# A change to a kernel

A Trainium2 kernel in Tile for eight cores. Each change is traced through the code before it is run; then its result is given, and at the end why.

## The inputs

From the reference program:

~~~python
D_MODEL = 1024
BATCH = 1
SEQ = 256
DEPTH = 2
D_MIX = D_MODEL
NSA_HEADS = 8
NSA_KV_GROUPS = 2
NSA_HEAD_DIM = 64
NSA_REP = NSA_HEADS // NSA_KV_GROUPS
CMP_BLOCK = 32
CMP_STRIDE = 16
CMP_HIDDEN = 128
SEL_BLOCK = 64
SEL_TOPN = 16
WINDOW = 512
Q_BLOCK = 128
HG_HEADS = 4
HG_DK = 128
HG_DV = 128
HG_CHUNK = 64
D_FF = 2816
ROPE_THETA = 10000.0
EPS = 1e-6
NEG = -1e30
NSA_Q_COLS = NSA_HEADS * NSA_HEAD_DIM
NSA_KV_COLS = NSA_KV_GROUPS * NSA_HEAD_DIM
NSA_GATE_COLS = 3 * NSA_HEADS
HG_K_COLS = HG_HEADS * HG_DK
HG_V_COLS = HG_HEADS * HG_DV
N_IN = NSA_Q_COLS + 6 * NSA_KV_COLS + NSA_GATE_COLS + 2 * HG_K_COLS + 2 * HG_V_COLS
kernel_name = "nsa_hgrn2_macaron_hybrid"
_first_inputs = setup_float32
_narrow_inputs = setup_float32
~~~

The reference program's inputs, by name, type and shape, before any split over the cores:

~~~text
x: bfloat16 [1, 256, 1024]
ffn1_norm: bfloat16 [2, 1024]
ffn1_w_gate: bfloat16 [2, 1024, 2816]
ffn1_w_up: bfloat16 [2, 1024, 2816]
ffn1_w_down: bfloat16 [2, 2816, 1024]
mix_norm: bfloat16 [2, 1024]
w_in: bfloat16 [2, 1024, 3352]
q_norm: bfloat16 [2, 64]
k_norm: bfloat16 [2, 3, 64]
cmp_pos: bfloat16 [2, 2, 32, 64]
cmp_w1: bfloat16 [2, 2, 32, 64, 128]
cmp_w2: bfloat16 [2, 2, 128, 64]
hgrn_lb_logits: bfloat16 [2, 512]
hgrn_out_norm: bfloat16 [2, 128]
w_out: bfloat16 [2, 1024, 1024]
ffn2_norm: bfloat16 [2, 1024]
ffn2_w_gate: bfloat16 [2, 1024, 2816]
ffn2_w_up: bfloat16 [2, 1024, 2816]
ffn2_w_down: bfloat16 [2, 2816, 1024]
~~~

## The kernel

This version passes the check below. Parts that the changes do not touch are left out, as marked.

~~~python
import math
import numpy as np
import ml_dtypes
import concourse.bass as bass
from concourse import mybir
ALU = mybir.AluOpType
ACTF = mybir.ActivationFunctionType
AX = mybir.AxisListType
F32 = mybir.dt.float32
F16 = mybir.dt.float16
BF = mybir.dt.bfloat16
I16 = mybir.dt.int16
# ... lines 13 to 16 left out
ZMIN = -44.0
# ... lines 18 to 24 left out
def make_consts():
    t = np.arange(128)
    ident = np.eye(128)
# ... lines 28 to 71 left out
class Ev:
    def __init__(self):
        self.t = None
class Sched:
# ... lines 76 to 82 left out
        self.end = 0.0
        self.n = 0
        self.fill = None
    def spawn(self, gen, prio, t=None):
        end = self.end
        th = dict(g=gen, p=prio, t=self.end if t is None else t, e=None, n=self.n)
        self.n += 1
        self.threads.append(th)
        self._advance(th)
        self.end = end
# ... lines 93 to 110 left out
    def run(self):
        while self.threads:
            best = None
            for th in self.threads:
# ... lines 115 to 120 left out
                else:
                    eng, c, a, f = r
                    s = max(th["t"] + (self.lat if th["e"] not in (None, eng) else 0.06), self.free.get(eng, 0.0))
                    if a:
                        s = self._bank_time(a, s)
                        if s is None:
                            continue
                    key = (s, th["p"], th["n"])
                if best is None or key < best[0]:
                    best = (key, th, s)
            assert best is not None, [t["r"] for t in self.threads]
            _, th, s = best
            r = th["r"]
            if r[0] == "W":
                th["t"] = s
                th["e"] = "W"
                self.end = s
# ... lines 138 to 145 stand in the diff
                self._settle(s)
                self.banks -= a
                if f:
                    self.pending.append((s + c, f))
            self._advance(th)
# ... lines 151 to 162 left out
def P(c, a=0, f=0):
    return ("P", c, a, f)
def A(c, f=0):
    return ("A", c, 0, f)
def D(c, f=0):
# ... lines 168 to 173 stand in the diff
    return ("AT", t)
def W_(ev):
    return ("W", ev)
# ... lines 177 to 183 stand in the diff
    dcb = nc.inline_tensor(cbn, name="cbf")
    dcs = nc.inline_tensor(csn, name="ccs")
    pid = nc.sync.partition_id()
    grp = pid // 4
    hh = pid // 2
    par = pid % 2
    S = Sched()
    from contextlib import ExitStack
    with ExitStack() as st:
        cp = st.enter_context(tc.sbuf_pool(name="const", bufs=1))
        wp = st.enter_context(tc.sbuf_pool(name="wts", bufs=1))
        sp = st.enter_context(tc.sbuf_pool(name="work", bufs=1))
        xp = st.enter_context(tc.sbuf_pool(name="xch", bufs=2))
        pp = st.enter_context(tc.psum_pool(name="ps", bufs=7))
        def bank(nm="b"):
            return pp.tile([128, 512], F32, name=nm, tag="b")
        SC.preload_act_table_set("natural_log_exp_and_others")
        zt = cp.tile([128, 512], BF, name="zt")
        V.memset(zt[:], 0.0)
        warm = pp.tile([128, 512], F32, name="warm", tag="warm", bufs=1)
        def fill(n):
            for _ in range(n):
                PE.matmul(warm[:], lhsT=zt[:, 0:128], rhs=zt[:], start=True, stop=True)
        S.fill = fill
        stream = []
        clock = [1.0]
        def ld(dst, src, cost, most=4.5):
            d = SP.dma_start(out=dst, in_=src)
            cost = max(cost, 0.4)
            j, held = len(stream) - 1, cost
            while j >= 0 and held + stream[j][1] <= most and len(stream) - j < 7:
                held += stream[j][1]
                j -= 1
            j = min(j, len(stream) - 2)
            if j >= 0:
                tc.add_manual_dep(
                    d.ins,
                    stream[j][0].ins.name,
                    mybir.DependencyInfo(mybir.DependencyClass.Sync, mybir.DependencyReason.DATA),
                    reason="stream",
                )
            stream.append((d, cost))
            clock[0] = max(clock[0], S.end) + 1.05 * cost
            return clock[0] + 2.2
        cb = cp.tile([128, 128 * 4 + 34], BF, name="cb")
        SC.dma_start(out=cb[:], in_=dcb[:, :])
        rowsA = cp.tile([32, 128], BF, name="rowsA")
        rowsB = cp.tile([32, 128], BF, name="rowsB")
        V.memset(rowsA[:], 0.0)
        V.memset(rowsB[:], 1.0)
        SC.dma_start(out=rowsA[0:8, :], in_=ins["ffn1_norm"][0].rearrange("(k p) -> k p", p=128))
        xt = cp.tile([128, 2, 1024], BF, name="xt")
        t_x = [ld(xt[:, a, :], ins["x"][0, 128 * a : 128 * a + 128, :], 0.78) for a in range(2)]
        identb, bones, causal = cb[:, 0:128], cb[:, 128:256], cb[:, 256:384]
# ... lines 238 to 244 stand in the diff
        ident = cp.tile([128, 128], F16, name="identh")
        cc3 = cp.tile([128, 3], F32, name="cc3")
        V.memset(onesh[:], 1.0)
        V.memset(cc3[:, 0:1], EPS)
        V.memset(cc3[:, 1:2], math.log(16.0))
# ... lines 250 to 259 stand in the diff
            ld(wg[:, 0:4, :], g3[:, 0:4, :], 1.1)
            tt.append(ld(wg[:, 4:8, :], g3[:, 4:8, :], 1.1))
            ld(wu[:, 0:4, :], u3[:, 0:4, :], 1.1)
# ... lines 263 to 269 stand in the diff
        lmask = cmt[:, 1152:1792]
        cst = cp.tile([128, 640], F16, name="cst")
        cosf, sinf, rotm = cst[:, 0:256], cst[:, 256:512], cst[:, 512:640]
        def load_mix(l):
            w = {}
            wi = ins["w_in"][l].rearrange("(k p) c -> p k c", p=128)
            DD = w["D"] = wp.tile([128, 8, 512], BF, name=f"wD{l}")
# ... lines 277 to 301 stand in the diff
                for h in range(2):
                    w["tc"] = ld(
                        w1[64 * c : 64 * c + 64, 16 * h : 16 * h + 16, :],
                        ins["cmp_w1"][l, c, 16 * h : 16 * h + 16].rearrange("l d e -> d l e"),
                        1.46,
                    )
            w["W2"] = wp.tile([128, 2, 64], BF, name=f"w2{l}")
            ld(w["W2"][:], ins["cmp_w2"][l].rearrange("c e d -> e c d"), 0.18)
            w["O"] = wp.tile([128, 1024], BF, name=f"wO{l}")
            ld(w["O"][0:64, :], ins["w_out"][l][bass.ds(pid * 64, 64), :], 0.4)
            w["to"] = ld(w["O"][64:128, :], ins["w_out"][l][bass.ds(pid * 64 + 512, 64), :], 0.4)
            return w
        W = {}
        W["ffn1", 0] = load_ffn("ffn1", 0)
        xo = cp.tile([128, 2, 128], BF, name="xo")
        ld(xo[:], ins["x"][0].rearrange("(a p) d -> p a d", p=128)[:, :, bass.ds(pid * 128, 128)], 0.36)
        rowsC = cp.tile([32, 128], BF, name="rowsC")
        V.memset(rowsC[:], 0.0)
# ... lines 320 to 330 stand in the diff
            t_lg = ld(lgr[:, l, :], ins["hgrn_lb_logits"][l : l + 1, bass.ds(hh * 128, 128)].broadcast_to([128, 128]), 0.18)
        W["ffn2", 0] = load_ffn("ffn2", 0)
        cols = cp.tile([128, 32], F32, name="cols")
        gfull = cols[:, 0:8]
        lbc = cp.tile([128, 4], F32, name="lbc")
        lbr = cp.tile([128, 3, 128], F32, name="lbr")
        omlb = lbc[:, 3:4]
        lbrow, omlbrow = lbr[:, 1, :], lbr[:, 2, :]
        def own_gain(n, l):
            i = {"ffn1": 8, "mix": 10, "ffn2": 12}[n] + l
            return cols[:, i : i + 1]
        def rows_in(rows, c0, n):
            ps = bank()
            PE.matmul(ps[:, 0:32], lhsT=rows[:], rhs=identb[0:32, 0:32], start=True, stop=True)
            yield D(0.08, f=1)
            V.tensor_copy(cols[:, c0 : c0 + n], ps[:, 0:n])
        ev = {}
        def E_(k):
            if k not in ev:
                ev[k] = Ev()
            return ev[k]
        def done(k):
            E_(k).t = S.end
# ... lines 354 to 357 left out
            V.tensor_copy(w["D"][:, :, 64:128], w["D"][:, :, 0:64])
            done(("dup", l))
        def prep_mix(l):
# ... lines 361 to 379 left out
            yield P(0.1, a=1)
            ps = bank()
            PE.matmul(ps[:, 0:32], lhsT=w["pos"][:], rhs=identb[0:32, 0:32], start=True, stop=True)
            yield D(0.1, f=1)
            posT = cp.tile([128, 32], BF, name=f"posT{l}")
            V.tensor_copy(posT[:], ps[:, 0:32])
            yield P(0.8, a=2)
            pb = [bank(), bank()]
            for i in range(32):
                for c in range(2):
                    h = slice(64 * c, 64 * c + 64)
# ... lines 391 to 394 left out
                        start=i == 0,
                        stop=i == 31,
                    )
            w["cb"] = cp.tile([128, 2], F32, name=f"cbias{l}")
            yield D(0.15, f=2)
# ... lines 400 to 425 stand in the diff
            w["ksw"] = cp.tile([128, 256], F16, name=f"ksw{l}")
            w["gl"] = cp.tile([128, 2, 16], F16, name=f"gl{l}")
            w["kcT"] = cp.tile([64, 16], F16, name=f"kcT{l}")
            w["V"] = [cp.tile([128, 256], F16, name=f"V{l}{h}") for h in range(2)]
        def wt(shape, dt, nm, a, bufs=1):
            return sp.tile(shape, dt, name=f"{nm}{a}", tag=f"{nm}{a}", bufs=bufs)
        xs = [None, None]
        def bc(ap, n):
            return ap.unsqueeze(1).to_broadcast([ap.shape[0], n, 128])
        def v3(ap, n):
            return ap.rearrange("p (n f) -> p n f", n=n)
        def own_cols():
            yield AT(t_rc)
            yield P(0.1, a=1)
            yield from rows_in(rowsC, 8, 6)
            yield P(0.2, a=1)
            ps = bank()
            for a in range(2):
                PE.matmul(ps[:, 128 * a : 128 * a + 128], lhsT=xo[:, a, :], rhs=identb, start=True, stop=True)
            for a in range(2):
                yield D(0.2, f=a)
# ... lines 447 to 453 stand in the diff
            yield A(0.19)
            act(r[:, 0:1], ssx, ACTF.Ln, bias=epsc, scale=1.0 / 1024)
            yield A(0.19)
            act(r[:, 1:2], r[:, 0:1], ACTF.Exp, bias=ln16c, scale=-0.5)
            R["rc"] = r[:, 1:2]
            R["erc"].t = S.end
            yield D(0.17)
            dg = wt([128, 128], F16, "rdiag", a)
            V.tensor_scalar(dg[:], identb, r[:, 1:2], None, ALU.mult)
            yield P(0.1, a=1)
            ps = bank()
            PE.matmul(ps[:, 0:128], lhsT=onesh[:], rhs=dg[:], start=True, stop=True)
            yield A(0.16, f=1)
            rb = wt([128, 128], F32, "rbc", a)
            act(rb[:], ps[:, 0:128], ACTF.Copy)
            R["rb"] = rb
            R["erb"].t = S.end
        def start_rstd(a, ssx):
            R = dict(erc=Ev(), erb=Ev())
            S.spawn(rstd(a, ssx, R), a)
            return R
        def first_inputs(a):
# ... lines 476 to 487 left out
            xa = xi[:].bitcast(F16)
            for q in range(2):
                yield P(0.4, a=1)
                ps = bank()
                for j in range(4):
                    k = 4 * q + j
                    PE.matmul(
                        ps[:, 128 * j : 128 * j + 128],
                        lhsT=xt[:, a, 128 * k : 128 * k + 128],
                        rhs=identb,
# ... lines 498 to 501 left out
                V.scalar_tensor_tensor(
                    xa[:, 4 * q : 4 * q + 4, 0:128],
                    v3(ps[:], 4),
                    1.0 / 16,
                    gfull[:, 4 * q : 4 * q + 4].unsqueeze(2).to_broadcast([128, 4, 128]),
                    ALU.mult,
                    ALU.mult,
                )
            return xa, ss[:]
        def ffn(n, l, a, xa, ssx):
# ... lines 512 to 637 stand in the diff
                SP.dma_start(out=outs[0][0, 128 * a : 128 * a + 128, :], in_=of[:].rearrange("p r f -> p (r f)"))
                return None
            payi = xp.tile([128, 130], I16, name=f"pay{a}")
            pay = payi[:].bitcast(F16)
            sq = wt([128, 128], BF, "sq", a)
# ... lines 643 to 653 stand in the diff
            yield D(0.07, f=1)
            V.tensor_copy(payi[:].bitcast(F32)[:, 64:65], ps2[:, 0:1])
            yield W_(ep)
            yield G()
            xi = xp.tile([128, 8, 130], I16, name=f"xall{a}")
            xa = xi[:].bitcast(F16)
            gather(xi[:], payi[:], f"ag{a}", dict(repeat="R p f -> S p R f"))
            yield L(wire())
# ... lines 662 to 664 left out
            return xa, ss[:]
        def mixer(l, a, xa, ssx):
            w = W["mix", l]
            R = start_rstd(a, ssx)
            t0 = 128 * a
            K = t0 + 128
            nt = K // 128
            n0, nn = (0, 7) if a == 0 else (7, 8)
            N = n0 + nn
            B = {}
            key = lambda s: ("m", l, a, s)
            vt = w["V"][a]
            Z = wt([128, 452], F16, "Z", a)
            sg = wt([128, 452], F16, "sg", a)
            P_ = wt([128, 528], F16, "P", a)
# ... lines 680 to 682 left out
            PT = wt([128, 4, 128], F16, "PT", a)
# ... lines 684 to 687 left out
            def hg():
                yield W_(E_(key("p4")))
                yield W_(R["erb"])
                rb, rc = R["rb"], R["rc"]
                Zc = wt([128, 452], F16, "Zc", a)
                yield D(0.33, f=1)
                V.tensor_tensor(v3(Z[:, 0:256], 2), v3(B["p4"][:, 0:256], 2), bc(rb[:], 2), ALU.mult)
                yield D(0.1)
                V.tensor_scalar(Zc[:, 0:128], Z[:, 0:128], ZMIN, None, ALU.max)
                yield D(0.1)
# ... lines 698 to 712 stand in the diff
                act(Lx[:, 0:451], Zc[:, 0:451], ACTF.Exp, scale=-1.0)
                yield A(0.47)
                act(Lx[:, 0:451], Lx[:, 0:451], ACTF.Ln, bias=1.0)
                elx = Ev()
                elx.t = S.end
                S.spawn(vcopy(), a + 2)
                lf = wt([128, 128], F16, "lf", a)
                def sig():
                    yield A(0.47)
                    act(sg[:, 0:451], Lx[:, 0:451], ACTF.Exp, scale=-1.0)
                    done(key("sg"))
                    yield D(0.14)
                    qk = wt([128, 2, 128], F16, "qk", a)
                    V.tensor_tensor(qk[:, 0, :], Zc[:, 0:128], sg[:, 0:128], ALU.mult)
                    B["q"] = qk[:, 0, :]
                    if l == 0:
                        B["k"] = sg[:, 128:256]
                    else:
                        yield D(0.17)
# ... lines 732 to 740 stand in the diff
                if l == 0:
                    yield D(0.2)
                    V.scalar_tensor_tensor(lf[:], Lx[:, 256:384], -1.0, Z[:, 256:384], ALU.mult, ALU.min)
                    S.spawn(sig(), a + 1)
                    yield D(0.1)
                    V.tensor_scalar(lf[:], lf[:], FLOOR, None, ALU.max)
                else:
                    yield W_(E_(("lb", 1)))
                    ls = wt([128, 128], F32, "ls", a)
                    yield D(0.2)
                    V.scalar_tensor_tensor(ls[:], Lx[:, 256:384], -1.0, Z[:, 256:384], ALU.mult, ALU.min)
                    S.spawn(sig(), a + 1)
                    yield A(0.2)
                    act(ls[:], ls[:], ACTF.Exp)
# ... lines 755 to 757 left out
                    V.tensor_tensor(ls[:], ls[:], lbrow, ALU.add)
# ... lines 759 to 871 left out
                V.scalar_tensor_tensor(ogt[:], po[:, 0:64], on[:, 1:2], B["gs"][:], ALU.mult, ALU.mult)
                done(key("ogt"))
            def nsa():
                yield W_(E_(key("p3")))
                yield W_(R["erb"])
                rb = R["rb"]
                p3 = B["p3"]
                qn = wt([128, 3, 128], F16, "qn", a)
                q2 = wt([128, 3, 128], BF, "q2", a)
# ... lines 881 to 884 left out
                ers = Ev()
                def vpart():
                    yield D(0.2, f=1)
                    V.tensor_tensor(
                        w["kv"][64:128, t0 : t0 + 128], p3[64:128, 256:384], rb[64:128, :], ALU.mult
                    )
                    done(key("vc"))
                yield A(0.51)
                act(qn[:].rearrange("p a b -> p (a b)"), p3[:, 0:384], ACTF.Copy)
                S.spawn(vpart(), a + 1)
                dE = wt([128, 128], BF, "dE", a)
                def norm():
                    yield D(0.27)
                    V.tensor_tensor(q2[:], qn[:], qn[:], ALU.mult)
                    yield P(0.35, a=1)
                    pss = bank()
                    PE.matmul(pss[:, 0:384], lhsT=bones, rhs=q2[:].rearrange("p a b -> p (a b)"), start=True, stop=False)
                    PE.matmul(pss[:, 0:384], lhsT=ones_b[:], rhs=bc(dE[:], 3), start=False, stop=True)
                    yield A(0.46, f=1)
                    act(lnv[:], pss[:, 0:384], ACTF.Ln, bias=eps2c, scale=1.0 / 64)
                    yield A(0.41)
                    act(rs[:].rearrange("p a b -> p (a b)"), lnv[:], ACTF.Exp, scale=-0.5)
                    ers.t = S.end
                S.spawn(norm(), a)
                yield A(0.2)
                act(dE[:], idE, ACTF.Copy, scale=ssx)
                yield D(0.27)
                V.tensor_tensor(t1[:], qn[:], bc(cosf[:, t0 : t0 + 128], 3), ALU.mult)
                yield D(0.27)
                V.tensor_tensor(t2[:], qn[:], bc(sinf[:, t0 : t0 + 128], 3), ALU.mult)
                yield W_(E_(("rope", l)))
                yield P(6 * MM, a=1)
                py = bank()
# ... lines 918 to 924 left out
                done(key("kcd"))
                yield D(0.2)
                V.tensor_tensor(qT[:], py[:, 0:128], rs[:, 0, :], ALU.mult)
                done(key("qT"))
                S.spawn(cmp(), a)
                yield D(0.2, f=1)
                V.tensor_tensor(w["ksw"][:, t0 : t0 + 128], py[:, 128:256], rs[:, 1, :], ALU.mult)
                done(key("ksw"))
# ... lines 933 to 935 left out
                for j in range(2):
# ... lines 937 to 940 left out
                    PE.matmul(sb[j][:, K - 128 : K], lhsT=identb, rhs=causal, start=False, stop=True)
                for j in range(2):
                    yield D(0.06 + 0.14 * nt)
                    V.reduce_max(mx[:, j : j + 1], sb[j][:, 0:K], axis=AX.X, negate=True)
                for j in range(2):
                    yield A(0.24 + 0.11 * nt, f=1)
                    act(
                        P_[:, K * j : K * j + K],
                        sb[j][:, 0:K],
                        ACTF.Exp,
                        bias=mx[:, j : j + 1],
                        accum_out=den[:, j : j + 1],
                    )
                yield W_(E_(key("sg")))
                yield D(0.09)
                V.reciprocal(den[:, 0:2], den[:, 0:2])
                yield D(0.07)
                V.tensor_tensor(den[:, 0:2], den[:, 0:2], sg[:, 449:451], ALU.mult)
# ... lines 959 to 978 stand in the diff
                    yield W_(E_(("m", l, 0, "kcd")))
                yield W_(E_(key("vc")))
                if a == 1:
                    yield W_(E_(("m", l, 0, "vc")))
                yield P(1.6, a=2)
                ph = [bank(), bank()]
                for i in range(32):
                    for c in range(2):
                        h = slice(64 * c, 64 * c + 64)
# ... lines 988 to 1034 left out
                yield A(0.24, f=1)
                act(P_[:, 512 : 512 + N], sc[:, 0:N], ACTF.Exp, bias=mx[:, 2:3], accum_out=den[:, 2:3])
                yield W_(E_(key("sg")))
                yield D(0.09)
                V.reciprocal(den[:, 2:3], den[:, 2:3])
                yield D(0.07)
                V.tensor_tensor(den[:, 2:3], den[:, 2:3], sg[:, 448:449], ALU.mult)
# ... lines 1042 to 1045 left out
                V.tensor_scalar(dg[:, 2, :], ident[:], den[:, 2:3], None, ALU.mult)
                yield P(0.06, a=1)
                pt2 = bank()
                PE.matmul(pt2[0:N, 0:128], lhsT=P_[:, 512 : 512 + N], rhs=dg[:, 2, :], start=True, stop=True)
                yield A(0.16, f=1)
                act(PTc[0:N, :], pt2[0:N, 0:128], ACTF.Copy)
# ... lines 1052 to 1058 stand in the diff
                    B["p4"] = bank()
                wl = w["D"][:, :, 384:512] if i == 0 else w["T"][:, :, 256:384]
                for k in range(8):
                    PE.matmul(
                        B["p4"][:, 128 * i : 128 * i + 128],
                        lhsT=wl[:, k, :],
                        rhs=xa[:, k, 0:128],
                        start=k == 0,
# ... lines 1067 to 1082 stand in the diff
                yield P(8 * MM, a=1 if i == 0 else 0)
                if i == 0:
                    B["p3"] = bank()
                for k in range(8):
                    PE.matmul(
                        B["p3"][:, 128 * i : 128 * i + 128],
                        lhsT=w["D"][:, k, 128 * i : 128 * i + 128],
                        rhs=xa[:, k, 0:128],
                        start=k == 0,
# ... lines 1092 to 1098 stand in the diff
                yield W_(E_(("m", l, 0, "V")))
            yield W_(E_(key("ogt")))
            yield P(0.06 * (2 * nt + 2), a=1)
            pc = bank()
            steps = [(w["V"][i], 64 * j, PT[:, nt * j + i, :]) for j in range(2) for i in range(nt)]
            for i, (vv, o, r) in enumerate(steps):
                PE.matmul(pc[0:64, 0:128], lhsT=vv[:, o : o + 64], rhs=r, start=i == 0, stop=False)
            PE.matmul(pc[0:64, 0:128], lhsT=vcm[0:N, :], rhs=PTc[0:N, :], start=False, stop=True)
            PE.matmul(pc[64:128, 0:128], lhsT=ogt[:], rhs=ident[:], start=True, stop=True)
            yield D(0.2, f=1)
# ... lines 1109 to 1119 stand in the diff
                        rhs=cat[:],
                        start=True,
# ... lines 1122 to 1128 stand in the diff
        for l in range(2):
            stages += [("ffn1", l, ("mix", l)), ("mix", l, ("ffn2", l)), ("ffn2", l, ("ffn1", l + 1) if l == 0 else None)]
        def half(a):
            if a == 1:
                yield AT(t_x[1])
            cur = yield from first_inputs(a)
            for n, l, nxt in stages:
                xa, ssx = cur
                if n == "mix":
                    part = yield from mixer(l, a, xa, ssx)
                    fac = 16.0
                else:
                    part = yield from ffn(n, l, a, xa, ssx)
                    fac = 8.0
                done((n, l, a, "done"))
                cur = yield from exchange(a, part, fac, own_gain(*nxt) if nxt else None)
        def later():
            yield W_(E_(("ffn1", 0, 1, "done")))
            W["ffn1", 1] = load_ffn("ffn1", 1)
            W["mix", 1] = load_mix(1)
            alloc_mix(1)
            S.spawn(dup(1), 5)
            S.spawn(prep_mix(1), 6)
            yield W_(E_(("ffn2", 0, 1, "done")))
            W["ffn2", 1] = load_ffn("ffn2", 1)
        alloc_mix(0)
        ET = mybir.EngineType
        with tc.manual_schedule(engines={ET.PE, ET.Activation, ET.DVE}):
            S.end = 0.0
            S.spawn(half(0), 0, t=0.0)
            S.spawn(half(1), 1, t=0.0)
# ... lines 1160 to 1164 stand in the diff
~~~

## The check

Each version is built for the chip and then run in the instruction-level simulator with its race detector on. The run must end, and the outputs must be finite and agree with the reference within bounds. A version can fail by a data race, a semaphore race, a deadlock, NaN or inf, wrong values, a read of memory that it has not written, or a refusal by the build. The simulator fills memory that was never written with NaN and refuses most reads of bytes that still belong to an earlier tile. Tile gives a tile its slot at its first write; tiles of one tag take their slots in the order in which the code first writes them, while other ready work may be reordered; a deadlock over slots is found when the kernel is built. The race detector takes semaphore waits and drains, with what follows from them, as order. Queue order serves between TensorE's matmuls and transposes, except in the row-tile case below; on another engine it does not order a compute instruction's write after an earlier compute instruction's read, whatever the distance. It also counts as data races, when nothing orders them, two engines on one PSUM bank and 32-partition quadrant, reads included; two matmuls from different row tiles of one tiling mode into one bank and quadrant; and two Pool instructions in which different Q7 cores both read or both write the same 16 partitions, the cores being counted from each operand's start partition. A wait on an engine's compute instruction covers its earlier compute instructions. Most reads of SBUF or PSUM bytes last written under another tensor's name are refused, padding included.

## Change 1, to the kernel above

~~~diff
--- before.py
+++ after.py
@@ -138,8 +138,8 @@
             else:
                 eng, c, a, f = r
                 gap = s - self.free.get("P", 0.0)
-                if eng == "P" and self.fill and gap > 0.5:
-                    self.fill(int(0.5 * gap / 0.22))
+                if eng == "P" and self.fill and gap > 0.4:
+                    self.fill(int(0.8 * gap / 0.24))
                 self.now, self.end = s, s + c
                 self.free[eng] = s + c
                 th["t"], th["e"] = s + c, eng
@@ -168,6 +168,8 @@
     return ("D", c, 0, f)
 def G():
     return ("G", 0.05, 0, 0)
+def Q(c):
+    return ("Q", c, 0, 0)
 def L(t):
     return ("L", t)
 def AT(t):
@@ -177,7 +179,7 @@
 MM = 0.06
 def kernel(tc, ins, outs):
     nc = tc.nc
-    V, SC, PE, SP = nc.vector, nc.scalar, nc.tensor, nc.sync
+    V, SC, PE, SP, GP = nc.vector, nc.scalar, nc.tensor, nc.sync, nc.gpsimd
     act = SC.activation
     cmn, cbn, csn = make_consts()
     dcm = nc.inline_tensor(cmn, name="cmask")
@@ -238,7 +240,8 @@
         cmask = cb[:, 384:416]
         oneb, validc = cb[:, 416:417], cb[:, 417:418]
         idE = cb[:, 418:546]
-        identf = cp.tile([128, 128], F32, name="identf")
+        idf8 = cp.tile([128, 128], F32, name="idf8")
+        idf16 = cp.tile([128, 128], F32, name="idf16")
         onesh = cp.tile([128, 128], F16, name="onesh")
         ones_b = cp.tile([128, 128], BF, name="onesb")
         V.memset(ones_b[:], 1.0)
@@ -250,10 +253,16 @@
         V.memset(cc3[:, 2:3], EPS * EPS / 256)
         eps2c = cc3[:, 2:3]
         epsc, ln16c = cc3[:, 0:1], cc3[:, 1:2]
+        wbuf = []
+        for i in range(2):
+            wg = wp.tile([128, 8, 352], BF, name=f"wg{i}")
+            wu = wp.tile([128, 8, 352], BF, name=f"wu{i}")
+            wd = wp.tile([128, 3, 1024], BF, name=f"wd{i}")
+            wbuf.append((wg, wu, wd))
+        GP.memset(wbuf[0][2][0:32, 2, :], 0.0)
+        GP.memset(wbuf[1][2][0:32, 2, :], 0.0)
         def load_ffn(n, l):
-            wg = wp.tile([128, 8, 352], BF, name=f"wg{n}{l}", tag="wg", bufs=2)
-            wu = wp.tile([128, 8, 352], BF, name=f"wu{n}{l}", tag="wu", bufs=2)
-            wd = wp.tile([128, 3, 1024], BF, name=f"wd{n}{l}", tag="wd", bufs=2)
+            wg, wu, wd = wbuf[0 if n == "ffn1" else 1]
             g3 = ins[n + "_w_gate"][l].rearrange("(k p) c -> p k c", p=128)
             u3 = ins[n + "_w_up"][l].rearrange("(k p) c -> p k c", p=128)
             tt = []
@@ -263,7 +272,7 @@
             tt.append(ld(wu[:, 4:8, :], u3[:, 4:8, :], 1.1))
             ld(wd[:, 0, :], ins[n + "_w_down"][l][0:128], 0.8)
             ld(wd[:, 1, :], ins[n + "_w_down"][l][128:256], 0.8)
-            tt.append(ld(wd[0:96, 2, :], ins[n + "_w_down"][l][256:352], 0.6))
+            tt.append(ld(wd[32:128, 2, :], ins[n + "_w_down"][l][256:352], 0.6))
             return wg, wu, wd, tt
         cmt = cp.tile([128, 1152 + 640], F16, name="cmt")
         mcat = cmt[:, 0:1152]
@@ -277,25 +286,31 @@
             T = w["T"] = wp.tile([128, 8, 452], BF, name=f"wT{l}")
             def lw(dst, off, n):
                 return ld(dst, wi[:, :, bass.ds(off, n)], 0.73 if n < 128 else 1.46)
-            lw(DD[:, :, 384:512], hh * 128 + 1304, 128)
-            w["t4"] = lw(T[:, :, 256:384], hh * 128 + 1816, 128)
+            lw(T[:, :, 256:384], hh * 128 + 1816, 128)
             lw(T[:, :, 384:448], pid * 64 + 2840, 64)
             lw(T[:, :, 448:451], pid * 3 + 1280, 3)
-            lw(T[:, :, 0:64], grp * 64 + 896, 64)
-            lw(T[:, :, 64:128], grp * 64 + 1152, 64)
-            lw(T[:, :, 128:192], pid * 64 + 2328, 64)
-            w["t5"] = lw(T[:, :, 192:256], pid * 64 - par * 128 + 2392, 64)
+            w["t5a"] = w["t4"] = lw(DD[:, :, 384:512], hh * 128 + 1304, 128)
             w["tq"] = lw(DD[:, :, 0:64], pid * 64, 64)
             lw(DD[:, :, 128:192], grp * 64 + 768, 64)
             lw(DD[:, :, 192:256], grp * 64 + 1024, 64)
             lw(DD[:, :, 256:320], grp * 64 + 512, 64)
             w["t3"] = lw(DD[:, :, 320:384], grp * 64 + 640, 64)
+            lw(T[:, :, 0:64], grp * 64 + 896, 64)
+            lw(T[:, :, 64:128], grp * 64 + 1152, 64)
+            lw(T[:, :, 128:192], pid * 64 + 2328, 64)
+            w["t5"] = lw(T[:, :, 192:256], pid * 64 - par * 128 + 2392, 64)
             w["pos"] = wp.tile([32, 128], BF, name=f"pos{l}")
             ld(w["pos"][:].rearrange("l (c d) -> l c d", c=2), ins["cmp_pos"][l].rearrange("c l d -> l c d"), 0.05)
             if l == 0:
                 w["ts"] = ld(cst[:], dcs[:, :], 0.5)
                 ld(cmt[:, 0:1152], dcm[:, 0:1152], 0.9)
                 w["tm"] = ld(cmt[:, 1152:1792], dcm[:, 1152:1792], 0.5)
+                for h in range(2):
+                    o = slice(64 * h, 64 * h + 64)
+                    ld(rowsB[0:2, o], ins["q_norm"][:, :], 0.02)
+                    ld(rowsB[2:4, o], ins["k_norm"][:, 1 + h, :], 0.02)
+                    ld(rowsB[4:6, o], ins["k_norm"][:, 0, :], 0.02)
+                ld(rowsB[8:10, 64:128], ins["hgrn_out_norm"][:, bass.ds(par * 64, 64)], 0.02)
                 w["tB"] = ld(rowsB[6:8, :], ins["hgrn_lb_logits"][:, bass.ds(hh * 128, 128)], 0.02)
             w1 = w["W1"] = wp.tile([128, 32, 128], BF, name=f"w1{l}")
             for c in range(2):
@@ -320,11 +335,6 @@
         ld(rowsC[0:2, :], ins["ffn1_norm"][:, bass.ds(pid * 128, 128)], 0.02)
         ld(rowsC[2:4, :], ins["mix_norm"][:, bass.ds(pid * 128, 128)], 0.02)
         t_rc = ld(rowsC[4:6, :], ins["ffn2_norm"][:, bass.ds(pid * 128, 128)], 0.02)
-        for h in range(2):
-            SC.dma_start(out=rowsB[0:2, 64 * h : 64 * h + 64], in_=ins["q_norm"][:, :])
-            SC.dma_start(out=rowsB[2:4, 64 * h : 64 * h + 64], in_=ins["k_norm"][:, 1 + h, :])
-            SC.dma_start(out=rowsB[4:6, 64 * h : 64 * h + 64], in_=ins["k_norm"][:, 0, :])
-        SC.dma_start(out=rowsB[8:10, 64:128], in_=ins["hgrn_out_norm"][:, bass.ds(SC.partition_id() % 2 * 64, 64)])
         W["mix", 0] = load_mix(0)
         lgr = cp.tile([128, 2, 128], BF, name="lgr")
         for l in range(2):
@@ -400,26 +410,28 @@
             for c in range(2):
                 V.tensor_copy(w["cb"][:, c : c + 1], pb[c][:, 0:1])
             done(("prep", l))
-            if l == 1:
-                yield D(0.1)
-                V.tensor_tensor(lbc[:, 0:1], cols[:, 20:21], cols[:, 21:22], ALU.subtract)
-                yield A(0.2)
-                act(lbc[:, 1:2], lbc[:, 0:1], ACTF.Exp)
-                yield D(0.3)
-                V.tensor_scalar(lbc[:, 1:2], lbc[:, 1:2], 1.0, None, ALU.add)
-                V.reciprocal(lbc[:, 2:3], lbc[:, 1:2])
-                V.tensor_scalar(lbc[:, 3:4], lbc[:, 2:3], -1.0, 1.0, ALU.mult, ALU.add)
-                yield D(0.2)
-                V.tensor_tensor(lbr[:, 0, :], lgr[:, 0, :], lgr[:, 1, :], ALU.subtract)
-                yield A(0.3)
-                act(lbr[:, 0, :], lbr[:, 0, :], ACTF.Exp)
-                yield D(0.2)
-                V.tensor_scalar(lbr[:, 0, :], lbr[:, 0, :], 1.0, None, ALU.add)
-                yield D(0.8)
-                V.reciprocal(lbr[:, 1, :], lbr[:, 0, :])
-                yield D(0.2)
-                V.tensor_scalar(lbr[:, 2, :], lbr[:, 1, :], -1.0, 1.0, ALU.mult, ALU.add)
-            done(("lb", l))
+        def prep_lb():
+            yield W_(E_(("rope", 0)))
+            yield AT(t_lg + 1.0)
+            yield D(0.1)
+            V.tensor_tensor(lbc[:, 0:1], cols[:, 20:21], cols[:, 21:22], ALU.subtract)
+            yield A(0.2)
+            act(lbc[:, 1:2], lbc[:, 0:1], ACTF.Exp)
+            yield D(0.3)
+            V.tensor_scalar(lbc[:, 1:2], lbc[:, 1:2], 1.0, None, ALU.add)
+            V.reciprocal(lbc[:, 2:3], lbc[:, 1:2])
+            V.tensor_scalar(lbc[:, 3:4], lbc[:, 2:3], -1.0, 1.0, ALU.mult, ALU.add)
+            yield D(0.2)
+            V.tensor_tensor(lbr[:, 0, :], lgr[:, 0, :], lgr[:, 1, :], ALU.subtract)
+            yield A(0.3)
+            act(lbr[:, 0, :], lbr[:, 0, :], ACTF.Exp)
+            yield D(0.2)
+            V.tensor_scalar(lbr[:, 0, :], lbr[:, 0, :], 1.0, None, ALU.add)
+            yield D(0.8)
+            V.reciprocal(lbr[:, 1, :], lbr[:, 0, :])
+            yield D(0.2)
+            V.tensor_scalar(lbr[:, 2, :], lbr[:, 1, :], -1.0, 1.0, ALU.mult, ALU.add)
+            done(("lb", 1))
         def alloc_mix(l):
             w = W["mix", l]
             w["kv"] = cp.tile([128, 256], F16, name=f"kv{l}")
@@ -447,7 +459,9 @@
                 xs[a] = wt([128, 128], F32, "xs", a, bufs=2)
                 V.tensor_copy(xs[a][:], ps[:, 128 * a : 128 * a + 128])
             yield D(0.2)
-            V.tensor_copy(identf[:], identb)
+            yield D(0.3)
+            V.tensor_scalar(idf8[:], identb, 1.0 / 8, None, ALU.mult)
+            V.tensor_scalar(idf16[:], identb, 1.0 / 16, None, ALU.mult)
             done("own")
         def rstd(a, ssx, R):
             r = wt([128, 2], F32, "rcol", a)
@@ -512,126 +526,122 @@
             wg, wu, wd, tt = W[n, l]
             R = start_rstd(a, ssx)
             hT = wt([128, 3, 128], F16, "hT", a)
-            yield AT(tt[0])
-            groups = ((0, 1), (2,))
-            for gi, fs in enumerate(groups):
-                m = len(fs)
-                pn = 128 if gi == 0 else 96
-                pg = None
-                for wi_, w in enumerate((wg, wu)):
-                    if wi_ == 1 and gi == 0:
-                        yield AT(tt[1])
-                    for i, f in enumerate(fs):
-                        yield P(8 * MM, a=1 if (wi_ == 0 and i == 0) else 0)
-                        if pg is None:
-                            pg = bank()
-                        for k in range(8):
-                            PE.matmul(
-                                pg[0:pn, 128 * (wi_ * m + i) : 128 * (wi_ * m + i + 1)],
-                                lhsT=w[:, k, 128 * f : 128 * f + pn],
-                                rhs=xa[:, k, 0:128],
-                                start=k == 0,
-                                stop=k == 7,
-                            )
-                S.spawn(act_group(n, l, a, gi, m, pn, pg, R, hT, fs), a)
+            offs = (0, 128, 224)
+            bk = []
+            for wi_, w in enumerate((wg, wu)):
+                yield AT(tt[wi_])
+                for f in range(3):
+                    yield P(8 * MM, a=1 if f == 0 else 0)
+                    if f == 0:
+                        bk.append(bank())
+                    for k in range(8):
+                        PE.matmul(
+                            bk[wi_][:, 128 * f : 128 * f + 128],
+                            lhsT=w[:, k, offs[f] : offs[f] + 128],
+                            rhs=xa[:, k, 0:128],
+                            start=k == 0,
+                            stop=k == 7,
+                        )
+                if wi_ == 0:
+                    eu = Ev()
+                    ez = Ev()
+                    S.spawn(ffn_act(n, l, a, bk[0], R, hT, ez, eu), a)
+                else:
+                    S.spawn(ffn_up(a, bk[1], R, ez, eu), a)
             part = xp.tile([128, 8, 128], F16, name=f"part{a}")
-            yield W_(E_((n, l, a, "h", 0)))
-            yield W_(E_((n, l, a, "h", 1)))
+            yield W_(E_((n, l, a, "h")))
             yield AT(tt[2])
-            for q in range(2):
-                ps = None
-                for j in range(4):
-                    d = 4 * q + j
-                    yield P(3 * MM, a=1 if j == 0 else 0)
-                    if j == 0:
-                        ps = bank()
+            for q in range(4):
+                yield P(6 * MM, a=1)
+                ps = bank()
+                for j in range(2):
+                    d = 2 * q + j
                     for f in range(3):
-                        kn = 128 if f < 2 else 96
                         PE.matmul(
                             ps[:, 128 * j : 128 * j + 128],
-                            lhsT=wd[0:kn, f, 128 * d : 128 * d + 128],
-                            rhs=hT[0:kn, f, :],
+                            lhsT=wd[:, f, 128 * d : 128 * d + 128],
+                            rhs=hT[:, f, :],
                             start=f == 0,
                             stop=f == 2,
                         )
                 S.spawn(copy_part(part, ps, q, None, (n, l, a, "part")), a)
-            for q in range(2):
+            for q in range(4):
                 yield W_(E_((n, l, a, "part", q)))
-            done((n, l, a, "parts"))
             return part
         def copy_part(part, ps, q, scale, key):
-            if q == 0:
-                yield A(0.48, f=1)
-                act(part[:, 0:4, :], v3(ps[:], 4), ACTF.Copy, scale=scale or 1.0)
+            o = part[:, 2 * q : 2 * q + 2, :]
+            if q % 2 == 0:
+                yield A(0.27, f=1)
+                act(o, v3(ps[:, 0:256], 2), ACTF.Copy, scale=scale or 1.0)
             else:
-                yield D(0.6, f=1)
+                yield D(0.33, f=1)
                 if scale:
-                    V.tensor_scalar(part[:, 4:8, :], v3(ps[:], 4), scale, None, ALU.mult)
+                    V.tensor_scalar(o, v3(ps[:, 0:256], 2), scale, None, ALU.mult)
                 else:
-                    V.tensor_copy(part[:, 4:8, :], v3(ps[:], 4))
+                    V.tensor_copy(o, v3(ps[:, 0:256], 2))
             done(key + (q,))
-        def act_group(n, l, a, gi, m, pn, ps, R, hT, fs):
+        def ffn_act(n, l, a, ps, R, hT, ez, eu):
+            z = ez.z = wt([128, 3, 128], F16, "z", a)
+            zc = wt([128, 3, 128], F16, "zc", a)
+            e = wt([128, 3, 128], F32, "e", a)
+            s = wt([128, 3, 128], F16, "s", a)
             yield W_(R["erb"])
-            rb = R["rb"]
-            z = wt([128, m, 128], F16, f"z{m}", a)
-            zc = wt([128, m, 128], F16, f"zc{m}", a)
-            u = wt([128, m, 128], F16, f"u{m}", a)
-            e = wt([128, m, 128], F32, f"e{m}", a)
-            s = wt([128, m, 128], F16, f"s{m}", a)
-            b = bc(rb[0:pn, :], m)
-            yield D(0.06 + 0.14 * m)
-            V.tensor_tensor(z[0:pn], v3(ps[0:pn, 0 : 128 * m], m), b, ALU.mult)
-            yield D(0.06 + 0.04 * m)
-            V.tensor_scalar(zc[0:pn], z[0:pn], ZMIN, None, ALU.max)
-            eu = Ev()
-            def up():
-                yield D(0.06 + 0.14 * m, f=1)
-                V.scalar_tensor_tensor(
-                    u[0:pn], v3(ps[0:pn, 128 * m : 256 * m], m), 1.0 / 16, b, ALU.mult, ALU.mult
-                )
-                yield D(0.06 + 0.07 * m)
-                V.tensor_tensor(u[0:pn], u[0:pn], z[0:pn], ALU.mult)
-                eu.t = S.end
-            S.spawn(up(), a)
-            yield A(0.09 + 0.11 * m)
-            act(e[0:pn], zc[0:pn], ACTF.Exp, scale=-1.0)
-            yield A(0.09 + 0.11 * m)
-            act(e[0:pn], e[0:pn], ACTF.Ln, bias=1.0)
-            yield A(0.09 + 0.11 * m)
-            act(s[0:pn], e[0:pn], ACTF.Exp, scale=-1.0)
+            yield D(0.47, f=1)
+            V.tensor_tensor(z[:], v3(ps[:, 0:384], 3), bc(R["rb"][:], 3), ALU.mult)
+            ez.t = S.end
+            yield D(0.17)
+            V.tensor_scalar(zc[:], z[:], ZMIN, None, ALU.max)
+            yield A(0.42)
+            act(e[:], zc[:], ACTF.Exp, scale=-1.0)
+            yield A(0.42)
+            act(e[:], e[:], ACTF.Ln, bias=1.0)
+            yield A(0.42)
+            act(s[:], e[:], ACTF.Exp, scale=-1.0)
             yield W_(eu)
-            yield D(0.06 + 0.07 * m)
-            V.tensor_tensor(hT[0:pn, fs[0] : fs[0] + m, :], u[0:pn], s[0:pn], ALU.mult)
-            done((n, l, a, "h", gi))
+            yield D(0.27)
+            V.tensor_tensor(hT[:], eu.u[:], s[:], ALU.mult)
+            done((n, l, a, "h"))
+        def ffn_up(a, ps, R, ez, eu):
+            yield W_(R["erb"])
+            u = eu.u = wt([128, 3, 128], F16, "u", a)
+            yield D(0.47, f=1)
+            V.scalar_tensor_tensor(u[:], v3(ps[:, 0:384], 3), 1.0 / 16, bc(R["rb"][:], 3), ALU.mult, ALU.mult)
+            yield W_(ez)
+            yield D(0.27)
+            V.tensor_tensor(u[:], u[:], ez.z[:], ALU.mult)
+            eu.t = S.end
         def gather(dst, src, inc_stream, pat):
             with tc.collective(replica_groups=RG, shared_outs=[dst], sems=1, stream=inc_stream) as cc:
                 (recv,) = cc.sems
                 inc = cc.remote_dma_broadcast_einops(dst, src, remote_sem=recv, **pat)
                 cc.wait_inc(recv, inc, acquire=[dst])
         def wire():
-            return 2.3 if S.end > clock[0] else 3.5
+            return 2.1 if S.end > clock[0] else 3.5
         def exchange(a, part, factor, gain):
             yield G()
             rec = xp.tile([128, 8, 128], F16, name=f"rec{a}", tag=f"rec{a}")
             gather(rec[:], part[:], f"rs{a}", dict(rearrange="R p S f -> S p R f"))
-            yield L(wire())
+            t_rec = S.end + wire()
             if xs[a] is None:
                 yield W_(E_("own"))
-            yield P(8 * MM, a=1)
+            idf = idf8 if factor == 8.0 else idf16
+            yield P(0.3, a=1)
             ps = bank()
+            if gain is None:
+                PE.matmul(ps[:, 0:128], lhsT=xs[a][:], rhs=idf[:], start=True, stop=False)
+            else:
+                PE.matmul(ps[:, 0:128], lhsT=idf[:], rhs=xs[a][:], start=True, stop=False)
+            yield AT(t_rec)
+            yield P(8 * MM)
             for r in range(8):
-                PE.matmul(ps[:, 0:128], lhsT=ident[:], rhs=rec[:, r, :], start=r == 0, stop=r == 7)
-            yield D(0.2, f=1)
-            xn = wt([128, 128], F32, "xs", a, bufs=2)
-            V.scalar_tensor_tensor(xn[:], ps[:, 0:128], factor, xs[a][:], ALU.mult, ALU.add)
-            xs[a] = xn
+                if gain is None:
+                    PE.matmul(ps[:, 0:128], lhsT=rec[:, r, :], rhs=ident[:], start=False, stop=r == 7)
+                else:
+                    PE.matmul(ps[:, 0:128], lhsT=ident[:], rhs=rec[:, r, :], start=False, stop=r == 7)
             if gain is None:
-                yield P(0.3, a=1)
-                ps2 = bank()
-                PE.matmul(ps2[:, 0:128], lhsT=xn[:], rhs=identf[:], start=True, stop=True)
                 yield D(0.2, f=1)
                 pay = xp.tile([128, 128], BF, name=f"payf{a}", bufs=1)
-                V.tensor_copy(pay[:], ps2[:, 0:128])
+                V.tensor_scalar(pay[:], ps[:, 0:128], factor, None, ALU.mult)
                 yield G()
                 of = xp.tile([128, 8, 128], BF, name=f"outf{a}", tag=f"rec{a}")
                 gather(of[:], pay[:], f"ag{a}", dict(repeat="R p f -> S p R f"))
@@ -643,11 +653,15 @@
             ep = Ev()
             def scale():
                 yield D(0.2)
-                V.tensor_scalar(pay[:, 0:128], xn[:], gain, 1.0 / 16, ALU.mult, ALU.mult)
+                V.tensor_scalar(pay[:, 0:128], ps[:, 0:128], gain, factor / 16, ALU.mult, ALU.mult)
                 ep.t = S.end
+                yield D(0.2, f=1)
+                xn = wt([128, 128], F32, "xs", a, bufs=2)
+                V.tensor_scalar(xn[:], ps[:, 0:128], factor, None, ALU.mult)
+                xs[a] = xn
             S.spawn(scale(), a)
             yield A(0.2)
-            act(sq[:], xn[:], ACTF.Square)
+            act(sq[:], ps[:, 0:128], ACTF.Square, scale=factor)
             yield P(0.06, a=1)
             ps2 = bank()
             PE.matmul(ps2[:, 0:1], lhsT=sq[:], rhs=oneb, start=True, stop=True)
@@ -698,15 +712,16 @@
                 V.tensor_scalar(Zc[:, 128:256], Z[:, 128:256], -1.0, ZMIN, ALU.mult, ALU.max)
                 yield W_(E_(key("p5")))
                 yield D(0.26)
-                V.tensor_scalar(Zc[:, 256:451], B["p5"][:, 256:451], rc, ZMIN, ALU.mult, ALU.max)
+                V.tensor_scalar(Zc[:, 256:451], B["p5"][:, 0:195], rc, ZMIN, ALU.mult, ALU.max)
                 def zh():
-                    yield A(0.17)
-                    act(Z[:, 256:384], B["p5"][:, 256:384], ACTF.Copy, scale=rc)
+                    yield A(0.17, f=1)
+                    act(Z[:, 256:384], B["p5"][:, 0:128], ACTF.Copy, scale=rc)
                     done(key("zh"))
                 S.spawn(zh(), a + 1)
                 def vcopy():
+                    yield W_(E_(key("p6")))
                     yield A(0.36, f=1)
-                    act(vt[:], B["p5"][:, 0:256], ACTF.Copy, scale=rc)
+                    act(vt[:], B["p6"][:, 0:256], ACTF.Copy, scale=rc)
                     done(key("V"))
                 Lx = wt([128, 452], F32, "L", a)
                 yield A(0.47)
@@ -732,9 +747,9 @@
                         V.tensor_scalar(qk[:, 1, :], sg[:, 128:256], omlb, None, ALU.mult)
                         B["k"] = qk[:, 1, :]
                     done(key("qk"))
-                    yield D(0.1)
+                    yield Q(0.3)
                     gs = wt([128, 64], F16, "gs", a)
-                    V.tensor_tensor(gs[:], Zc[:, 384:448], sg[:, 384:448], ALU.mult)
+                    GP.tensor_tensor(gs[:], Zc[:, 384:448], sg[:, 384:448], ALU.mult)
                     B["gs"] = gs
                     done(key("gs"))
                 yield W_(E_(key("zh")))
@@ -959,20 +974,27 @@
                 for j in range(2):
                     yield D(0.17)
                     V.tensor_scalar(dg[:, j, :], ident[:], den[:, j : j + 1], None, ALU.mult)
-                yield P(2 * nt * MM, a=1)
-                pt1 = bank()
-                for j in range(2):
+                def ptj(j):
+                    yield P(nt * MM, a=1)
+                    pt1 = bank()
                     for i in range(nt):
                         PE.matmul(
-                            pt1[:, 128 * (nt * j + i) : 128 * (nt * j + i) + 128],
+                            pt1[:, 128 * i : 128 * i + 128],
                             lhsT=P_[:, K * j + 128 * i : K * j + 128 * i + 128],
                             rhs=dg[:, j, :],
                             start=True,
                             stop=True,
                         )
-                yield D(0.06 + 0.28 * nt, f=1)
-                V.tensor_copy(PT[:, 0 : 2 * nt, :], v3(pt1[:, 0 : 256 * nt], 2 * nt))
-                done(key("PT"))
+                    o, x = PT[:, nt * j : nt * j + nt, :], v3(pt1[:, 0 : 128 * nt], nt)
+                    if j == 0:
+                        yield D(0.06 + 0.14 * nt, f=1)
+                        V.tensor_copy(o, x)
+                    else:
+                        yield A(0.06 + 0.11 * nt, f=1)
+                        act(o, x, ACTF.Copy)
+                    done(key(("PT", j)))
+                for j in range(2):
+                    S.spawn(ptj(j), a)
             def cmp():
                 yield W_(E_(("prep", l)))
                 if a == 1:
@@ -1052,7 +1074,14 @@
                 done(key("PTc"))
             S.spawn(hg(), a)
             S.spawn(nsa(), a)
-            yield AT(w["t4"])
+            yield AT(w["t5a"])
+            yield P(8 * 0.09, a=1)
+            B["p5"] = bank()
+            for k in range(8):
+                PE.matmul(
+                    B["p5"][:, 0:195], lhsT=xa[:, k, 0:128], rhs=w["T"][:, k, 256:451], start=k == 0, stop=k == 7
+                )
+            done(key("p5"))
             for i in range(2):
                 yield P(8 * MM, a=1 - i)
                 if i == 0:
@@ -1067,16 +1096,6 @@
                         stop=k == 7,
                     )
             done(key("p4"))
-            yield AT(w["t5"])
-            for i in range(2):
-                yield P(4 * 0.2, a=1 - i)
-                if i == 0:
-                    B["p5"] = bank()
-                for k in range(4 * i, 4 * i + 4):
-                    PE.matmul(
-                        B["p5"][:, 0:451], lhsT=xa[:, k, 0:128], rhs=w["T"][:, k, 0:451], start=k == 0, stop=k == 7
-                    )
-            done(key("p5"))
             yield AT(w["t3"])
             yield W_(E_(("dup", l)))
             for i in range(3):
@@ -1092,7 +1111,18 @@
                         stop=k == 7,
                     )
             done(key("p3"))
-            yield W_(E_(key("PT")))
+            yield AT(w["t5"])
+            for i in range(2):
+                yield P(4 * 0.11, a=1 - i)
+                if i == 0:
+                    B["p6"] = bank()
+                for k in range(4 * i, 4 * i + 4):
+                    PE.matmul(
+                        B["p6"][:, 0:256], lhsT=xa[:, k, 0:128], rhs=w["T"][:, k, 0:256], start=k == 0, stop=k == 7
+                    )
+            done(key("p6"))
+            yield W_(E_(key(("PT", 0))))
+            yield W_(E_(key(("PT", 1))))
             yield W_(E_(key("PTc")))
             yield W_(E_(key("V")))
             if a == 1:
@@ -1109,11 +1139,11 @@
             cat = wt([128, 128], F16, "cat", a)
             V.tensor_scalar(cat[:], pc[:, 0:128], cols[:, 22 + l : 23 + l], None, ALU.mult)
             part = xp.tile([128, 8, 128], F16, name=f"part{a}")
-            for q in range(2):
-                yield P(4 * MM, a=1)
+            for q in range(4):
+                yield P(2 * MM, a=1)
                 ps = bank()
-                for j in range(4):
-                    d = 4 * q + j
+                for j in range(2):
+                    d = 2 * q + j
                     PE.matmul(
                         ps[:, 128 * j : 128 * j + 128],
                         lhsT=w["O"][:, 128 * d : 128 * d + 128],
@@ -1122,7 +1152,7 @@
                         stop=True,
                     )
                 S.spawn(copy_part(part, ps, q, 1.0 / 16, key("part")), a)
-            for q in range(2):
+            for q in range(4):
                 yield W_(E_(key("part") + (q,)))
             return part
         stages = []
@@ -1160,5 +1190,6 @@
             S.spawn(own_cols(), 2, t=0.0)
             S.spawn(dup(0), 5, t=0.0)
             S.spawn(prep_mix(0), 6, t=0.0)
+            S.spawn(prep_lb(), 8, t=0.0)
             S.spawn(later(), 7, t=0.0)
             S.run()
~~~

### Trace

1. The hunks, in order.
 - `fill`: new gap threshold and count of matmuls into `warm`.
 - `Q(c)`: a four-tuple for a new scheduler engine name. `GP = nc.gpsimd`.
 - `identf` is replaced by `idf8` and `idf16`.
 - `wbuf`: two fixed weight sets in place of tags `wg`, `wu`, `wd`, and two Pool memsets of `wd[0:32, 2, :]`. The third down-projection slice goes to partitions 32:128.
 - `load_mix`: new load order, `t5a` added, and `rowsB` loads moved from SC to SP.
 - `prep_lb` is split out of `prep_mix(1)`.
 - `ffn` is rewritten: two banks, offsets 0/128/224, four down-projection banks. `copy_part` works by quarters.
 - `exchange`: the residual is added in PSUM; `scale()` and the square read `ps` directly.
 - Mixer: `p5` is split into `p5` (195 columns) and `p6` (256 columns); `gs` moves to Pool; `PT` becomes two threads; the output goes in quarters.

2. `fill` writes only `warm`, every time with `start=True, stop=True` from `zt`, which is memset. For a gap of 2.4 the count rises from 5 to 8. In `run`, `Q` takes the `else` branch, `eng, c, a, f = r`, as the four-tuple of `G` does, so it unpacks.

3. FFN geometry. The per-core width is 2816/8 = 352. The offsets give columns 0:128, 128:256 and 224:352, so `hT[0:32, 2]` repeats hidden columns 224:256 and `hT[32:128, 2]` holds 256:352. Are columns 224:256 counted twice? `wd[32:128, 2, :]` receives down rows 256:352, and `GP.memset(...[0:32, 2, :], 0.0)` makes the repeated rows contribute finite × 0. No load writes partitions 0:32 of slice 2, so the zeros survive the layer 1 reload. Both memsets start at partition 0, so the same Q7 cores serve the same partitions, in different tensors. Tile orders the memset before the PE read. Correct.

4. Weight reuse. `load_ffn("ffn1", 1)` now overwrites the very tile of layer 0, so every layer 0 read must be emitted first. `later` waits only for `("ffn1", 0, 1, "done")`. Half 0 starts at 0.0 with priority 0, while half 1 also waits `AT(t_x[1])`; both are gated by the same `tt` times, so half 0's matmuls precede half 1's. The DMA then waits for the recorded reads. `ffn2` uses set 1 by the same rule. The names `wg0`, `wg1` are distinct, as `V{l}{h}` are for tiles that are live together in a `bufs=1` pool. Closed.

5. FFN banks. Three groups go into `bk[0]` at columns 0, 128 and 256, each finished at `k == 7` before the next `start`. By the Trainium skill's PSUM page `first_mm` clears bits and not data, so finished groups keep their sums. Both activation threads read columns 0:384 over all 128 partitions, all written. `ez.z` is assigned in `ffn_act` before its first yield, and `ffn_up` waits `W_(ez)` before using it; `eu.u` is set before `eu.t`. `hT` is complete before the `"h"` event. Down projection: q = 0 covers d = 0, 1, and q = 3 covers d = 6, 7; `part[:, 2q:2q+2]` covers 0:8. All four events are awaited.

6. Exchange algebra. Non-final: `idf.T @ xs` gives xs/f, plus the sum of `rec[r]`, later multiplied by f. For f = 8 and 16 these are exact powers of two. Final: `lhsT=xs` with `rhs=idf` gives the transpose of xs/f, and `lhsT=rec[:, r, :]` with `rhs=ident` gives the matching transposes. Only the idf matmul has `start=True`; matmuls that come in between use other banks, since live tiles never share one. The idf matmul has fp32 on both sides, as the removed `xn`/`identf` matmul had. `Square` with `scale=factor` gives (f·ps)², and `gain * factor/16` matches the old scaling. Values agree.

7. `ps` now has readers on DVE (twice) and ACT. Is that a bank conflict? Tile serializes pairs of two engines on the same bank within a tensor. The scheduler counts the bank as free after the second DVE read, possibly before `Square` is emitted, but the real slot release depends on all accessors. A cycle would need the square held behind ACT work that depends on the blocked matmul. The square is ready as early as the DVE reads, and ACT work that depends on a later matmul becomes ready later. Only a full set of seven banks and lost priority ties could make it; not shown.

8. Does the idf matmul always follow the writes of `idf8`? The guard is `if xs[a] is None: yield W_(E_("own"))`, and `own_cols` sets `xs[a]` two or three DVE yields before it writes `idf8`. There is a gap: if the check falls after `xs[1]` is set and the matmul is emitted before `V.tensor_scalar(idf8...)`, the read precedes the write. The old code used `identf` only at the end.

9. The size of that gap. `t_rc` lies behind `xo` and three `rowsC` loads, each charged at least 0.4: 4 × 0.42 = 1.68 after `tt[2]`. Half 0 needs about four 0.36 matmul steps and a copy after its `"h"` event before its check, while `own_cols` has two PE steps and the copies to do at priority 2. Half 0 may see None and wait, or check after `own_cols` is done. Half 1 checks about 1.5 later, in the region where `own_cols` finishes. The bad interval is the 0.4 of the second copy and the empty `D(0.2)`, less the latency between `G` and `P`: a few tenths at most. The value of `lat` is left out, so this is possible but narrow.

10. Mixer columns. T columns 256:451 become `p5` 0:195: `Zc[:, 256:451]` reads 0:195, `zh` reads 0:128, and `vcopy` reads `p6` 0:256 after `W_(E_(key("p6")))`. Widths match. `t5a` follows the loads of T 256:451 and of D 384:512; `t3` and `t5` follow theirs, and Tile orders the true accesses. `p5` is released at `zh`, emitted after the DVE read; `p6` at `vcopy`. Each half can now hold four banks, eight against seven in all, but `rstd` takes its bank after roughly 1.5 of time and the four groups need about 4.0, so `p4`, `p5` and `p3` start freeing first. No hang is seen.

11. `gs` on Pool: fp16 operands, all in SBUF, start partition 0. `Zc[:, 384:448]` was written by the 256:451 instruction and `sg` by ACT. The Trainium skill bars Pool from PSUM. `B["gs"]` is set before its event. Legal.

12. `PT`: for nt = 2, j = 0 writes slots 0:2 and j = 1 slots 2:4; the reader uses `nt * j + i`, after both events. Each thread has its own bank.

13. `prep_lb` reads `cols[:, 20:22]` after `("rope", 0)`; the lines that set that event and call `rows_in(rowsB, ...)` are left out. `("lb", 1)` is still set before the one printed waiter continues. The `rowsB` loads on SP follow the memset, and `par` comes from `nc.sync.partition_id()`, the right engine.

14. Space: `idf16` adds 512 bytes per partition; the FFN tiles keep their totals.

15. Weighing: the riskiest new access is the matmul on `idf8`, guarded through `xs[a] is None` and `done("own")`; half 0 is expected to wait and half 1 to come after or fully before. If that narrow window were hit, the result would be a read of unwritten memory. The forecast is a pass.

Verdict before the run: it passes the check (chance of passing: 75 in 100).

### Result

The version read memory that it had not written, or went out of bounds.

~~~text
concourse.bass_interp.WorkerFailure: Worker process crashed during simulation: 1 (exit code 1), 2 (exit code 1), 3 (exit code 1), 4 (exit code 1), 5 (exit code 1), 6 (exit code 1), 7 (exit code 1), 8 (exit code 1)
Worker 1 raised RuntimeError: Attempt to read data for sbuf tensor dE1_870 (id: 150) accessed memory that's uninitialized
(The other workers' errors are in this exception's `raised`, and on stderr.)
~~~

## Trying a fix

The message says that `dE1_870`, the tile `dE` of half 1, is read unwritten. Its one printed reader is the second matmul into `pss` in `norm()`. `nsa` spawns `norm()` first and writes `dE` only after its own `yield A(0.2)`; `norm` yields D and P and waits for no event. `run` emits the earliest start, ties going to the lower priority number, so when other ACT work delays the copy, the matmul is emitted first. The change set this off by retiming: likely `p5` before `p3`, which brings `hg`'s ACT chain earlier, and the new copies on ACT. A repair must order the copy's emission before the matmul; an event just before the P keeps `q2` early. The same slip is step 8's gap: `xs[a]` being set does not prove `idf8` and `idf16` written. Testing the event "own" mends it.

~~~diff
--- before.py
+++ after.py
@@ -623,5 +623,5 @@
             gather(rec[:], part[:], f"rs{a}", dict(rearrange="R p S f -> S p R f"))
             t_rec = S.end + wire()
-            if xs[a] is None:
+            if E_("own").t is None:
                 yield W_(E_("own"))
             idf = idf8 if factor == 8.0 else idf16
@@ -909,7 +909,9 @@
                 S.spawn(vpart(), a + 1)
                 dE = wt([128, 128], BF, "dE", a)
+                edE = Ev()
                 def norm():
                     yield D(0.27)
                     V.tensor_tensor(q2[:], qn[:], qn[:], ALU.mult)
+                    yield W_(edE)
                     yield P(0.35, a=1)
                     pss = bank()
@@ -924,4 +926,5 @@
                 yield A(0.2)
                 act(dE[:], idE, ACTF.Copy, scale=ssx)
+                edE.t = S.end
                 yield D(0.27)
                 V.tensor_tensor(t1[:], qn[:], bc(cosf[:, t0 : t0 + 128], 3), ALU.mult)
~~~

The event is set only after the copy into `dE` is emitted, so the matmul can no longer come first. `norm` waits before it takes a bank, and the copy needs nothing from `norm`, so no cycle arises. The identity tiles are now covered by their own event. No space is added. The waits shift the emitted order, so another unguarded pair, or trouble from the bank that `scale()` releases before `Square` is emitted, could still show. Chance of passing: 77 in 100.

The patched version passed the check.

The pass bears out that `dE` lacked an emission order, and `yield W_(edE)` cures that; the patched version was not run on a chip. The "own" hunk was not tested alone. One correction: "likely `p5` before `p3`" names no change, since the order was `p4`, `p5`, `p3` already; `p5` now precedes `p4`. `later` still waits for half 1's "done" alone.

## Why change 1 failed

Tile derives dependencies from the order in which the code emits accesses, so a read emitted before its write gets no producer and no semaphore. Before the change no printed event kept the copy ahead of the matmul; only the scheduler's picks did, by modelled start times, free banks and ties. Which pick turned them round was not printed.

On a chip the variance would take in stale SBUF bytes in place of the epsilon term: harm, by the code (not run).

The trace in hindsight. No step visited `norm`. The trace followed rewritten lines and left alone the unchanged mixer code whose emission times those lines move.

Step 8 found the right class of fault at `idf8`, but step 9 judged it narrow by estimate and step 15 set it aside. The patched version closes that gap with `E_("own").t is None`; no run showed a fault there.

Step 14 holds: the merged `z`, `zc`, `u`, `e` and `s` tiles take as many bytes as the former pairs of two slices and one. Step 7's remark on the early bank count was left unproved. Step 15 called the `idf8` access the riskiest, which ranked only new accesses, and its forecast of a pass was wrong.

To carry over. When a change shifts costs or order in a scheduler that emits by modelled time, check every spawned thread, unchanged ones included: every read must be emitted after its write. The thread's own order, a write emitted before the spawn, or a wait on any event that can be set only after the write is emitted gives that order.
